# A change to a kernel

A Trainium2 kernel in Tile. Each change is traced through the code before it is run; then its result is given, and at the end why.

## The inputs

From the reference program:

~~~python
D_MODEL = 1024
BATCH = 1
SEQ = 1024
DEPTH = 1
CHUNK = 64
QBLK = 128
N_MIXERS = 4
N_MEM = 256
ATT_HEADS = 16
ATT_HD = D_MODEL // ATT_HEADS
ML_HEADS = 4
ML_DK = D_MODEL // 2 // ML_HEADS
ML_DV = D_MODEL // ML_HEADS
GLA_HEADS = 4
GLA_DK = D_MODEL // 2 // GLA_HEADS
GLA_DV = D_MODEL // GLA_HEADS
GLA_RANK = 16
GLA_TAU = 16.0
XA_HEADS = 4
XA_HD = D_MODEL // XA_HEADS
D_FF = 2816
CONV_W = 3
DN_ALPHA = (2.0 * DEPTH) ** 0.25
DN_BETA = (8.0 * DEPTH) ** -0.25
LN_EPS = 1e-5
RMS_EPS = 1e-6
FOX_F_BIAS = 2.0
ML_F_BIAS = 3.0
SB_IN = 3 * D_MODEL
FOX_IN = 3 * D_MODEL + ATT_HEADS
ML_WIDTHS = [ML_HEADS * ML_DK, ML_HEADS * ML_DK, ML_HEADS * ML_DV, ML_HEADS * ML_DV, ML_HEADS, ML_HEADS]
GLA_WIDTHS = [GLA_HEADS * GLA_DK, GLA_HEADS * GLA_DK, GLA_HEADS * GLA_DV, GLA_HEADS * GLA_DV, GLA_RANK]
kernel_name = 'hybrid_sb_fox_mlstm_gla_trunk'
F32 = jnp.float32
_drawn_inputs = setup_inputs
def setup_inputs(seed: int = 0) -> dict:
    key = jax.random.key(seed)
    ks = iter(jax.random.split(key, 32))
    D = D_MODEL
    n_occ = [len(range(m, DEPTH, N_MIXERS)) for m in range(N_MIXERS)]
    nrm = lambda shape, s: jax.random.normal(next(ks), shape, F32) * s
    return {
        'x': jax.random.normal(next(ks), (BATCH, SEQ, D), F32),
        'mem': jax.random.normal(next(ks), (BATCH, N_MEM, D), F32),
        'ln_g': 1.0 + nrm((DEPTH, 3, D), 0.02),
        'ln_b': nrm((DEPTH, 3, D), 0.02),
        'mix_wo': _dense(next(ks), (DEPTH, D, D), D, DN_BETA),
        'sb_win': _dense(next(ks), (n_occ[0], D, SB_IN), D),
        'fox_win': _dense(next(ks), (n_occ[1], D, FOX_IN), D),
        'fox_bf': FOX_F_BIAS + nrm((n_occ[1], ATT_HEADS), 0.1),
        'ml_win': _dense(next(ks), (n_occ[2], D, sum(ML_WIDTHS)), D),
        'ml_bi': nrm((n_occ[2], ML_HEADS), 0.1),
        'ml_bf': ML_F_BIAS + nrm((n_occ[2], ML_HEADS), 0.1),
        'gla_win': _dense(next(ks), (n_occ[3], D, sum(GLA_WIDTHS)), D),
        'gla_wa2': _dense(next(ks), (n_occ[3], GLA_RANK, GLA_HEADS * GLA_DK), GLA_RANK),
        'gla_ba': nrm((n_occ[3], GLA_HEADS * GLA_DK), 0.1),
        'gla_norm_g': 1.0 + nrm((n_occ[3], GLA_DV), 0.02),
        'xa_wq': _dense(next(ks), (DEPTH, D, D), D),
        'xa_wkv': _dense(next(ks), (DEPTH, D, 2 * D), D),
        'xa_wo': _dense(next(ks), (DEPTH, D, D), D, DN_BETA),
        'ffn_up': _dense(next(ks), (DEPTH, D, 2 * D_FF), D),
        'ffn_conv': _dense(next(ks), (DEPTH, CONV_W, 1, 2 * D_FF), CONV_W),
        'ffn_conv_b': nrm((DEPTH, 2 * D_FF), 0.02),
        'ffn_down': _dense(next(ks), (DEPTH, D_FF, D), D_FF, DN_BETA),
    }
def setup_inputs(seed=0):
    import zlib
    import numpy as np
    out = dict(_drawn_inputs(seed))
    spreads = {}
    factors = {'ffn_conv_b': 6.444}
    for name, (base, spread) in spreads.items():
        noise = np.random.default_rng([zlib.crc32(name.encode()), seed]).standard_normal(out[name].shape)
        drawn = base * np.exp(spread * noise) if base else spread * noise
        out[name] = __import__('jax').numpy.asarray(drawn.astype(out[name].dtype))
    for name, factor in factors.items():
        out[name] = (out[name] * factor).astype(out[name].dtype)
    return out
~~~

## The kernel

This version passes the check below. Parts that the changes do not touch are left out, as marked.

~~~python
from contextlib import ExitStack
import numpy as np
import concourse.bass as bass
import concourse.tile as tile
import concourse.bacc as bacc
from concourse import mybir
from concourse.bass_utils import run_bass_kernel_spmd
from concourse.masks import make_identity
F32 = mybir.dt.float32
R = mybir.dt.float32r
AF = mybir.ActivationFunctionType
ALU = mybir.AluOpType
AX = mybir.AxisListType
PSUM = bass.MemoryType.PSUM
DRAM = bass.MemoryType.DRAM
P = 128
D = 1024
T = 1024
KT = D // P
NTB = T // P
H = 16
M = 256
XH = 4
NFF = 22
ALPHA = 2.0 ** 0.25
EPS = 1e-5
def trunk(ctx, tc, out, xT, xn, memT, wqk, wv, wo, xq, xk, xv, xo, up, cw, dn, lng, lnb):
    nc = tc.nc
    pool = tc.tile_pool
    const = ctx.enter_context(pool(name="const", bufs=1))
    wrawp = ctx.enter_context(pool(name="wraw", bufs=2))
    whlp = ctx.enter_context(pool(name="whl", bufs=2))
    smallp = ctx.enter_context(pool(name="small", bufs=4))
    ps = ctx.enter_context(pool(name="ps", bufs=1, space=PSUM))
    dram = ctx.enter_context(pool(name="dram", bufs=1, space=DRAM))
    ident = const.tile([P, P], F32, name="ident")
    make_identity(nc, ident)
    mhalf = const.tile([P, 1], F32, name="mhalf")
    nc.vector.memset(mhalf, -0.5)
    o_d = [dram.tile([P, KT, P], F32, name=f"o_d{i}") for i in range(NTB)]
    o2_d = [[dram.tile([P, n, P], F32, name=f"o2_d{i}_{n}") for n in (6, 2)] for i in range(NTB)]
    km_d = [dram.tile([P, M], F32, name=f"km_d{i}") for i in range(KT)]
    vm_d = dram.tile([P, 2, D], F32, name="vm_d")
    h1_d = [dram.tile([P, D], F32, name=f"h1_d{i}") for i in range(NTB)]
    h2_d = [dram.tile([P, D], F32, name=f"h2_d{i}") for i in range(NTB)]
    def acc_tile(shape=(P, 512), name="acc"):
        return ps.tile(list(shape), F32, name=name, tag="acc", bufs=2)
    def pv_tile(shape=(P, 512), name="pv"):
        return ps.tile(list(shape), F32, name=name, tag="pv", bufs=2)
    def z_tile(shape=(P, 512), name="z"):
        return ps.tile(list(shape), F32, name=name, tag="z", bufs=2)
    def tp_tile(shape=(P, 512), name="tp"):
        return ps.tile(list(shape), F32, name=name, tag="tp", bufs=2)
    def split(src, hi, lo, eng_hi="act", eng_lo="dve"):
        if eng_hi == "act":
            nc.scalar.copy(out=hi, in_=src)
        elif eng_hi == "dve":
            nc.vector.tensor_copy(out=hi, in_=src)
        else:
            nc.gpsimd.tensor_scalar(out=hi, in0=src, scalar1=1.0, scalar2=0.0, op0=ALU.mult, op1=ALU.add)
        if eng_lo == "dve":
            nc.vector.tensor_tensor(out=lo, in0=src, in1=hi.bitcast(F32), op=ALU.subtract)
        else:
            nc.gpsimd.tensor_tensor(out=lo, in0=src, in1=hi.bitcast(F32), op=ALU.subtract)
    def load_w(src, eng_hi="pool", eng_lo="pool", dst=None, raw=None):
        if raw is None:
            raw = wrawp.tile([P, 1024], F32, name="wraw")
        nc.sync.dma_start(out=raw, in_=src)
        if dst is None:
            hl = whlp.tile([P, 2, 1024], R, name="whl")
        else:
            hl = dst
        split(raw, hl[:, 0], hl[:, 1], eng_hi, eng_lo)
        return hl
    def mm3(o, lh, ll, rh, rl, first, last):
        nc.tensor.matmul(o, lhsT=lh, rhs=rh, start=first, stop=False)
        nc.tensor.matmul(o, lhsT=lh, rhs=rl, start=False, stop=False)
        nc.tensor.matmul(o, lhsT=ll, rhs=rh, start=False, stop=last)
    xTc = ExitStack()
    xTp = xTc.enter_context(pool(name="xTp", bufs=1, side="right"))
    att_c = ExitStack()
    att = att_c.enter_context(pool(name="att", bufs=1))
    att2 = att_c.enter_context(pool(name="att2", bufs=1))
    att3_c = ExitStack()
    att3 = att3_c.enter_context(pool(name="att3", bufs=1))
    xh = xTp.tile([P, KT, T], R, name="xh")
    xl = xTp.tile([P, KT, T], R, name="xl")
    def halves():
        return ((n, slice(512 * n, 512 * n + 512)) for n in range(2))
    def qk_tiles(h):
        return [(att2 if h % 2 else att3).tile([P, T], R, name=f"{n}{h % 2}") for n in ("q1", "q2", "k1")]
    def evacuate(acc, n=512):
        pj = att.tile([P, 512], F32, name="pj", bufs=3)
        nc.scalar.copy(out=pj[:, :n], in_=acc)
        return pj[:, :n]
    def qk_out(qk, acc, ns):
        q1, q2, k1 = qk
        pj = evacuate(acc)
        for dst, r in ((q1, slice(0, 64)), (k1, slice(64, 128))):
            nc.scalar.copy(out=dst[r, ns], in_=pj[r])
        nc.gpsimd.tensor_tensor(out=q1[64:128, ns], in0=pj[0:64], in1=q1[0:64, ns].bitcast(F32), op=ALU.subtract)
        nc.gpsimd.tensor_tensor(out=k1[0:64, ns], in0=pj[64:128], in1=k1[64:128, ns].bitcast(F32), op=ALU.subtract)
        nc.sync.dma_start(out=q2[0:64, ns].bitcast(F32), in_=q1[64:128, ns].bitcast(F32))
        nc.sync.dma_start(out=q2[64:128, ns].bitcast(F32), in_=q1[0:64, ns].bitcast(F32))
    def v_out(pair, acc, n):
        vst, vend = pair
        vT = att.tile([P, 514], F32, name="vT", bufs=2)
# ... lines 108 to 111 left out
        nc.scalar.copy(out=vT[:, 2:514], in_=acc)
        nc.scalar.copy(out=vend[:, 4 * n:4 * n + 4], in_=vT[:, 129:514:P])
        dv = att.tile([P, 512], F32, name="pj", bufs=3)
# ... lines 115 to 120 left out
    CHUNK = 512
    def proj_part(w, acc, kt, ns):
        mm3(acc, w[:, 0, kt], w[:, 1, kt], xh[:, kt, ns], xl[:, kt, ns], kt == 0, kt == KT - 1)
    def weights(src):
        raw = wrawp.tile([P, 1024], F32, name="wraw")
        nc.sync.dma_start(out=raw, in_=src)
        hl = whlp.tile([P, 2, 1024], R, name="whl")
        for c in range(0, 1024, CHUNK):
            split(raw[:, c:c + CHUNK], hl[:, 0, c:c + CHUNK], hl[:, 1, c:c + CHUNK], "pool", "pool")
        return hl.rearrange("p a (k m) -> p a k m", k=KT)
    def vst_tile(pr):
        p = att2 if pr % 2 else att3
        return p.tile([P, KT, 2, 128], R, name=f"vst{pr % 2}"), p.tile([P, NTB], F32, name=f"vend{pr % 2}")
    heads = {}
    pairs = {}
# ... lines 136 to 159 left out
    def z_piece(h, i, sig):
        q1, q2, k1 = heads[h]
        tb = slice(P * i, P * i + P)
        S = P * (i + 1)
# ... lines 164 to 173 left out
    def t_piece(sigs, d, b0):
        last = b0 == 2 * d
        slots = [(b0, 0), (b0, 1)] + ([(b0 + 1, 1)] if last else [(b0 + 1, 0), (b0 + 1, 1)])
        wT = att.tile([P, 2, 4, P], R, name="wT", bufs=4)
        tp = tp_tile((P, 4, P))
        for k, (j, u) in enumerate(slots):
            nc.tensor.transpose(out=tp[:, k], in_=sigs[2 * d + u][:, P * j:P * j + P], identity=ident)
        k = len(slots)
        split(tp[:, :k], wT[:, 0, :k], wT[:, 1, :k])
        return wT
    def pv_piece(h, d, b0, wT, pv):
        vst, hh = pairs[h // 2][0], h % 2
        for j in (b0, b0 + 1):
            last = j == 2 * d + 1
            sl = slice(2, 3) if last else slice(2 * (j - b0), 2 * (j - b0) + 2)
            o = pv[:, int(last):]
            if last:
                nc.tensor.matmul(o[0:64], lhsT=vst[:, j, hh, 0:64], rhs=wT[:, 1, sl], start=False, stop=False)
            nc.tensor.matmul(o, lhsT=vst[:, j, hh], rhs=wT[:, 0, sl], start=j == 0, stop=last)
            if not last:
                nc.tensor.matmul(o[0:64], lhsT=vst[:, j, hh, 0:64], rhs=wT[:, 1, sl], start=False, stop=False)
    def o_piece(h, d, pv):
        r = slice(64 * (h % 2), 64 * (h % 2) + 64)
        if h % 2 == 0 and d == 3:
            state["oT"] = att.tile([P, NTB, P], F32, name="oT", bufs=2)
        vend = pairs[h // 2][1]
        t1 = att.tile([P, 2, P], F32, name="pv1", bufs=2)
# ... lines 201 to 207 left out
    ATT_PE = 0.109 * 36 * 2 + 0.218 * 20
    LEAD = -5
    LAG = 3
    def attention(others):
        seq = [(h, q) for h in range(H) for q in (((3, 0), (2, 1)) if h < H - 1 else ((2, 1), (0, 3)))]
        clock = {"t": 0.0, "n": 0}
        pend = []
        def spend(dt):
            clock["t"] += dt
            if clock["t"] > (H - 1) * ATT_PE:
                return
            while clock["n"] < LEAD + 24 * clock["t"] / ATT_PE:
                clock["n"] += 1
                next(others, None)
        def z_steps(h, quad, sigs):
            while h not in ready:
                next(others)
                clock["n"] += 1
            sig = att.tile([P, 18 * P], F32, name="sig", bufs=2)
            c = 0
            for d in quad:
                for i in (2 * d, 2 * d + 1):
                    sigs[i] = sig[:, c:c + P * (i + 1)]
                    c += P * (i + 1)
                    z_piece(h, i, sigs[i])
                    yield 0.109 * (i + 1)
        def flush():
            h, d, b0, wT, pv = pend.pop(0)
            pv_piece(h, d, b0, wT, pv)
            if b0 == 2 * d:
                o_piece(h, d, pv)
            return 0.436
        def t_steps(h, quad, sigs):
            for d in quad:
                pv = None
                for b0 in range(0, 2 * d + 2, 2):
                    wT = t_piece(sigs, d, b0)
                    yield 0.109 * (4 if b0 < 2 * d else 3)
                    if pv is None:
                        pv = pv_tile((P, 2, P), name="pv")
                    pend.append((h, d, b0, wT, pv))
                    if len(pend) > LAG:
                        yield flush()
# ... lines 251 to 275 left out
    wts = []
    def mem_steps():
        mp = mem_c.enter_context(pool(name="memp", bufs=1, side="right", reuse_waits="tile"))
        wop = mem_c.enter_context(pool(name="wop", bufs=1, side="right", reuse_waits="tile"))
        state["rp"] = mem_c.enter_context(pool(name="rp", bufs=2, side="right", reuse_waits="tile"))
        mh = mp.tile([P, KT, M], R, name="mh")
        ml = mp.tile([P, KT, M], R, name="ml")
        for k4 in range(2):
            mraw = wrawp.tile([P, 4, M], F32, name="wraw")
# ... lines 285 to 287 left out
        for n, ns in halves():
            accs = [acc_tile(name="vacc") for m in range(2)]
            for k2 in range(KT // 2):
                w = load_w(xv[n, k2], "act", "pool", raw=mp.tile([P, 1024], F32, name="xraw", bufs=2)).rearrange("p a (k m) -> p a k m", k=2)
# ... lines 292 to 299 left out
        for dq in range(KT):
            w = load_w(xk[dq], "pool", "pool", raw=mp.tile([P, 1024], F32, name="xraw", bufs=2)).rearrange("p a (k m) -> p a k m", k=KT)
            wts.append(load_w(wo[dq], "act", "dve", wop.tile([P, 2, D], R, name=f"wo{dq}")))
# ... lines 303 to 308 left out
    def other_steps():
        yield from proj_steps()
        xTc.close()
        while not state["att3 done"]:
            yield
        att3_c.close()
        yield from mem_steps()
    heads[0], heads[1], pairs[0], pairs[1] = qk_tiles(0), qk_tiles(1), vst_tile(0), vst_tile(1)
    w0, wv0 = [], []
    for k2 in range(KT // 2):
        for src, lst in ((wqk[0], w0), (wv[0], wv0)):
            cs = slice(2 * P * k2, 2 * P * k2 + 2 * P)
            if k2 == 0:
                lst += [wrawp.tile([P, 1024], F32, name="wraw"), whlp.tile([P, 2, 1024], R, name="whl")]
            nc.sync.dma_start(out=lst[0][:, cs], in_=src[:, cs])
            split(lst[0][:, cs], lst[1][:, 0, cs], lst[1][:, 1, cs], "pool", "pool")
        for kt in (2 * k2, 2 * k2 + 1):
            xr = att.tile([P, 18 * P], F32, name="sig", bufs=2)
# ... lines 327 to 336 left out
    for n, ns in halves():
        qk_out(heads[0], accs[n], ns)
    for n, ns in halves():
# ... lines 340 to 343 left out
    for _ in others:
        pass
    def load_ln(p, n):
        g = p.tile([P, D], F32, name="lng", bufs=1)
        b = p.tile([P, D], F32, name="lnb", bufs=1)
        nc.sync.dma_start(out=g, in_=lng[n:n + 1].broadcast_to([P, D]))
        nc.sync.dma_start(out=b, in_=lnb[n:n + 1].broadcast_to([P, D]))
        return g, b
    def layer_norm(r, g, b, spread=False):
        st = smallp.tile([P, 2, 6], F32, name="st")
        for c in range(2):
            nc.vector.bn_stats(out=st[:, c], in_=r[c])
        mv = smallp.tile([P, 2], F32, name="mv")
        nc.vector.bn_aggr(out=mv, in_=st)
        rs = smallp.tile([P, 1], F32, name="rs")
        nc.vector.tensor_scalar(out=rs, in0=mv[:, 1:2], scalar1=EPS, scalar2=None, op0=ALU.add)
        nc.gpsimd.tensor_tensor(out=rs, in0=rs, in1=mhalf, op=ALU.pow)
        if spread:
            nm = smallp.tile([P, 1], F32, name="nm")
            nc.vector.scalar_tensor_tensor(out=nm, in0=mv[:, 0:1], scalar=-1.0, in1=rs, op0=ALU.mult, op1=ALU.mult)
            for c in range(2):
                cs = slice(512 * c, 512 * c + 512)
                nc.scalar.activation(out=r[c], in_=r[c], func=AF.Identity, scale=rs, bias=nm)
                nc.gpsimd.tensor_tensor(out=r[c], in0=r[c], in1=g[:, cs], op=ALU.mult)
                nc.vector.tensor_tensor(out=r[c], in0=r[c], in1=b[:, cs], op=ALU.add)
            return
        for c in range(2):
            cs = slice(512 * c, 512 * c + 512)
            nc.vector.scalar_tensor_tensor(out=r[c], in0=r[c], scalar=mv[:, 0:1], in1=g[:, cs],
                                           op0=ALU.subtract, op1=ALU.mult)
            nc.vector.scalar_tensor_tensor(out=r[c], in0=r[c], scalar=rs, in1=b[:, cs],
                                           op0=ALU.mult, op1=ALU.add)
    def out_ln(k, i, src, wts, res, rp, gb, dst_d, evac):
        ob = wrawp.tile([P, KT, P], F32, name="wraw")
        obhl = whlp.tile([P, 2, KT, P], R, name="whl")
        k0 = 0
        for part in src[i] if isinstance(src[i], list) else [src[i]]:
            ks = slice(k0, k0 + part.shape[1])
            k0 = ks.stop
            (nc.sync if src is o2_d and ks.start else nc.scalar).dma_start(out=ob[:, ks], in_=part)
            split(ob[:, ks], obhl[:, 0, ks], obhl[:, 1, ks])
        r = [rp.tile([P, 512], F32, name=f"r{n}") for n in range(2)]
        for n in range(2):
            nc.scalar.dma_start(out=r[n], in_=res[i][:, 512 * n:512 * n + 512])
        accs = [(pv_tile if k % 2 else acc_tile)(name="yacc") for n in range(2)]
        for kt in range(KT):
            for n in range(2):
                ns = slice(512 * n, 512 * n + 512)
                mm3(accs[n], obhl[:, 0, kt], obhl[:, 1, kt], wts[kt][:, 0, ns], wts[kt][:, 1, ns],
                    kt == 0, kt == KT - 1)
        for n in range(2):
            nc.vector.scalar_tensor_tensor(out=r[n], in0=r[n], scalar=ALPHA, in1=accs[n],
                                           op0=ALU.mult, op1=ALU.add)
        layer_norm(r, *gb)
        for c in range(2):
            nc.sync.dma_start(out=dst_d[i][:, 512 * c:512 * c + 512], in_=r[c])
            tp = tp_tile((P, 4, P))
            for b in range(4):
                nc.tensor.transpose(out=tp[:, b], in_=r[c][:, P * b:P * b + P], identity=ident)
            evac(i, c, tp)
    att_c.close()
    h1c = ExitStack()
    h1p = h1c.enter_context(pool(name="h1p", bufs=1, reuse_waits="tile"))
    h1h = h1p.tile([P, KT, T], R, name="h1h")
    h1l = h1p.tile([P, KT, T], R, name="h1l")
    def h1_evac(i, c, tp):
        split(tp, h1h[:, 4 * c:4 * c + 4, P * i:P * i + P], h1l[:, 4 * c:4 * c + 4, P * i:P * i + P])
    with ExitStack() as c1:
        lnp = c1.enter_context(pool(name="ln1", bufs=1, side="right", reuse_waits="tile"))
        gb = load_ln(lnp, 0)
        for k, i in enumerate((4, 5, 2, 3, 0, 1, 6, 7)):
            out_ln(k, i, o_d, wts, xn, state["rp"], gb, h1_d, h1_evac)
    mem_c.close()
    wo2c = ExitStack()
    wo2p = wo2c.enter_context(pool(name="wo2p", bufs=1, side="right", reuse_waits="tile"))
    wts2 = [wo2p.tile([P, 2, D], R, name=f"wo2{kt}") for kt in range(KT)]
    with ExitStack() as c2:
        xp = c2.enter_context(pool(name="xp", bufs=2, side="right", reuse_waits="tile"))
        for hd in range(XH):
            kraw = xp.tile([P, 2, M], F32, name="kraw", bufs=1)
            for d in range(2):
                nc.sync.dma_start(out=kraw[:, d], in_=km_d[2 * hd + d])
            vraw = xp.tile([P, 2, M], F32, name="vraw", bufs=1)
            nc.sync.dma_start(out=vraw, in_=vm_d[:, :, M * hd:M * hd + M])
            kh = xp.tile([P, 2, 2, M], R, name="kh", bufs=1)
            vh = xp.tile([P, 2, 2, M], R, name="vh", bufs=1)
# ... lines 430 to 435 left out
            for th in range(2):
                ts = slice(512 * th, 512 * th + 512)
                q2 = xp.tile([P, 2, 2, 512], R, name="q2T")
# ... lines 439 to 444 left out
                pT = xp.tile([P, 2, 2, 512], R, name="pT")
                for b in range(4):
# ... lines 447 to 450 left out
                    nm = smallp.tile([P, 1], F32, name="nm")
                    nc.vector.reduce_max(out=nm, in_=s, axis=AX.X)
                    nc.vector.tensor_scalar(out=nm, in0=nm, scalar1=-1.0 / 16.0, scalar2=None, op0=ALU.mult)
                    p = xp.tile([P, M], F32, name="p", bufs=4)
                    sm = smallp.tile([P, 1], F32, name="sm")
                    nc.scalar.activation(out=p, in_=s, func=AF.Exp, bias=nm, scale=1.0 / 16.0, accum_out=sm)
                    nc.vector.reciprocal(out=sm, in_=sm)
                    nc.vector.tensor_scalar(out=p, in0=p, scalar1=sm, scalar2=None, op0=ALU.mult)
                    tp = tp_tile((P, 2, P), name="tpp")
                    for m in range(2):
                        nc.tensor.transpose(out=tp[:, m], in_=p[:, P * m:P * m + P], identity=ident)
                    split(tp, pT[:, 0, :, bs], pT[:, 1, :, bs])
                for d in range(2):
                    acc = pv_tile(name="o2acc")
                    for m in range(2):
                        vs = slice(P * d, P * d + P)
                        mm3(acc, vh[:, 0, m, vs], vh[:, 1, m, vs], pT[:, 0, m], pT[:, 1, m], m == 0, m == 1)
                    o2 = xp.tile([P, 4, P], F32, name="o2")
                    nc.scalar.copy(out=o2, in_=acc.rearrange("p (a b) -> p a b", a=4))
                    for b in range(4):
                        dst = o2_d[4 * th + b][hd == XH - 1]
                        nc.sync.dma_start(out=dst[:, (2 * hd + d) % 6], in_=o2[:, b])
    h1c.close()
    b4c = ExitStack()
    b4p = b4c.enter_context(pool(name="b4p", bufs=1, reuse_waits="tile"))
    bs = {n: b4p.tile([P, 2, 4, 512], R, name=f"b_{n}") for n in ("11", "21-11", "22", "12-22")}
    h2c = ExitStack()
    h2p = h2c.enter_context(pool(name="h2p", bufs=1, reuse_waits="tile"))
    h2f = h2p.tile([P, KT, T], F32, name="h2f")
    def h2_evac(i, c, tp):
        th, cs = i // 4, slice(P * (i % 4), P * (i % 4) + P)
        ts = slice(P * i, P * i + P)
        nc.scalar.copy(out=h2f[:, 4 * c:4 * c + 4, ts], in_=tp)
        if c == th:
            d = bs[("11", "22")[th]]
            split(h2f[:, 4 * c:4 * c + 4, ts], d[:, 0, :, cs], d[:, 1, :, cs])
        if c == 1:
            d = bs[("21-11", "12-22")[th]]
            t = lnp.tile([P, 4, P], F32, name="bt", bufs=2)
            x, y = h2f[:, 0:4, ts], h2f[:, 4:8, ts]
            x, y = (x, y) if th else (y, x)
            (nc.vector if i >= NTB - 2 else nc.gpsimd).tensor_tensor(out=t, in0=x, in1=y, op=ALU.subtract)
            split(t, d[:, 0, :, cs], d[:, 1, :, cs])
    def up_raw(c, raws=None):
        if raws is None:
            raw = wrawp.tile([P, 1024], F32, name="wraw")
            nc.sync.dma_start(out=raw, in_=up[c])
            return raw[:, 0:512], raw[:, 512:1024]
        for n in range(2):
            nc.sync.dma_start(out=raws[n], in_=up[c][:, 512 * n:512 * n + 512])
        return raws
    def first_operands(a21, a22, t):
        first = whlp.tile([P, 2, 2, 512], R, name="whl")
        split(a22, first[:, 0, 0], first[:, 0, 1], "act", "pool")
        nc.vector.tensor_tensor(out=t, in0=a21, in1=a22, op=ALU.add)
        split(t, first[:, 1, 0], first[:, 1, 1], "act", "pool")
        return first
    with ExitStack() as c3:
        lnp = c3.enter_context(pool(name="ln2", bufs=1, side="right", reuse_waits="tile"))
        rp = c3.enter_context(pool(name="rp2", bufs=2, side="right", reuse_waits="tile"))
        gb = load_ln(lnp, 1)
        early = []
        for i in range(NTB):
            out_ln(i, i, o2_d, wts2, h1_d, rp, gb, h2_d, h2_evac)
        for ch in (0, NFF):
            raws = [rp.tile([P, 512], F32, name=f"r{n}") for n in range(2)] if early else None
            t = lnp.tile([P, 512], F32, name="wt0", bufs=1)
            early.append(first_operands(*up_raw(ch + 1, raws), t))
    wo2c.close()
    e1c = ExitStack()
    b3p = e1c.enter_context(pool(name="b3p", bufs=1, side="right", reuse_waits="tile"))
    bs.update({n: b3p.tile([P, 2, 4, 512], R, name=f"b_{n}") for n in ("11+22", "11+12", "21+22")})
    e1a = e1c.enter_context(pool(name="e1a", bufs=1, side="right", reuse_waits="tile"))
    def operands(ch):
        a21, a22 = up_raw(ch + 1)
        first = early.pop(0) if early else first_operands(a21, a22, e1a.tile([P, 512], F32, name="wt", bufs=3))
        a11, a12 = up_raw(ch)
        ops = {"22": first[:, 0], "21+22": first[:, 1]}
        for n, x, y, op in (("11", a11, None, None), ("11+12", a11, a12, ALU.add), ("11+22", a11, a22, ALU.add),
                            ("21-11", a21, a11, ALU.subtract), ("12-22", a12, a22, ALU.subtract)):
            d = ops[n] = e1a.tile([P, 2, 512], R, name="ws", bufs=5)
            if y is not None:
                t = e1a.tile([P, 512], F32, name="wt", bufs=3)
                nc.vector.tensor_tensor(out=t, in0=x, in1=y, op=op)
                x = t
            split(x, d[:, 0], d[:, 1], "act", "pool")
        return {n: d.rearrange("p a (k m) -> p a k m", k=4) for n, d in ops.items()}
    def product(o, a, b, first, last):
        for k in range(4):
            mm3(o, a[:, 0, k], a[:, 1, k], b[:, 0, k], b[:, 1, k], first and k == 0, last and k == 3)
    first_ops = operands(0)
    for n, (x, y) in {"11+22": ((0, 0), (1, 1)), "11+12": ((0, 0), (0, 1)), "21+22": ((1, 0), (1, 1))}.items():
        for k in range(4):
            t = e1a.tile([P, 512], F32, name="wt", bufs=3)
            x_, y_ = (h2f[:, 4 * c + k, 512 * th:512 * th + 512] for c, th in (x, y))
            (nc.vector if k < 2 else nc.gpsimd).tensor_tensor(out=t, in0=x_, in1=y_, op=ALU.add)
            split(t, bs[n][:, 0, k], bs[n][:, 1, k])
    h2c.close()
    e1b = e1c.enter_context(pool(name="e1b", bufs=1, side="right", reuse_waits="tile"))
    cws = e1b.tile([P, 2 * NFF, 4], F32, name="cws")
    nc.sync.dma_start(out=cws, in_=cw)
    us = [e1b.tile([P, T + 2], F32, name=f"u{i}") for i in range(4)]
    for u in us:
        nc.vector.memset(u[:, 0:2], 0.0)
    def up_pair(ch, ops, ua, ub):
        h0, h1 = slice(2, 514), slice(514, 1026)
        def saved(o):
            t = e1a.tile([P, 512], F32, name="ms", bufs=4)
            nc.scalar.copy(out=t, in_=o)
            return t
        def combine(out, x, y, op=ALU.add):
            nc.vector.tensor_tensor(out=out, in0=x, in1=y, op=op)
        p = z_tile(name="m4")
        product(p, ops["22"], bs["21-11"], True, True)
        s4 = saved(p)
        q = z_tile(name="m2")
        product(q, ops["21+22"], bs["11"], True, True)
        combine(ub[:, h0], q, s4)
        r = acc_tile(name="m3")
        product(r, ops["11"], bs["12-22"], True, True)
        s3 = saved(r)
        s = pv_tile(name="m5")
        product(s, ops["11+12"], bs["22"], True, True)
        combine(ua[:, h1], s, s3)
        t = tp_tile(name="m1")
        product(t, ops["11+22"], bs["11+22"], True, True)
        combine(s3, t, s3)
        combine(s4, t, s4)
        combine(s3, s3, q, ALU.subtract)
        combine(s4, s4, s, ALU.subtract)
        q = acc_tile(name="m6")
        product(q, ops["21-11"], bs["11+12"], True, True)
        combine(ub[:, h1], q, s3)
        s = pv_tile(name="m7")
        product(s, ops["12-22"], bs["21+22"], True, True)
        combine(ua[:, h0], s, s4)
    def conv(u, ch, cv):
        for th in range(2):
            ts = slice(512 * th, 512 * th + 512)
            nc.scalar.activation(out=cv[:, ts], in_=u[:, 2 + 512 * th:514 + 512 * th], func=AF.Identity,
                                 scale=cws[:, ch, 2:3], bias=cws[:, ch, 3:4])
            for tap in range(2):
                nc.vector.scalar_tensor_tensor(out=cv[:, ts], in0=u[:, tap + 512 * th:tap + 512 * th + 512],
                                               scalar=cws[:, ch, tap:tap + 1], in1=cv[:, ts],
                                               op0=ALU.mult, op1=ALU.add)
    g_d = [dram.tile([P, T], F32, name=f"g_d{j}") for j in range(NFF)]
    for j in range(0, NFF, 2):
        gate = []
        for half in range(2):
            ch = j + NFF * half
            up_pair(ch, operands(ch) if ch else first_ops, *us[2 * half:2 * half + 2])
            for c in range(2):
                cv = e1b.tile([P, T], F32, name=f"cv{2 * half + c}")
                conv(us[2 * half + c], ch + c, cv)
                if half == 0:
                    nc.scalar.activation(out=cv, in_=cv, func=AF.Gelu_apprx_tanh)
                    gate.append(cv)
                else:
                    nc.vector.tensor_tensor(out=cv, in0=gate[c], in1=cv, op=ALU.mult)
                    nc.sync.dma_start(out=g_d[j + c], in_=cv)
    e1c.close()
    b4c.close()
    NH = NFF // 2
    plans = {1: (("11", "22", ALU.add), ("11", "22", ALU.add)),
             2: (("21", "22", ALU.add), ("11",)),
             3: (("11",), ("12", "22", ALU.subtract)),
             4: (("22",), ("21", "11", ALU.subtract)),
             5: (("11", "12", ALU.add), ("22",)),
             6: (("21", "11", ALU.subtract), ("11", "12", ALU.add)),
             7: (("12", "22", ALU.subtract), ("21", "22", ALU.add))}
    with ExitStack() as c4:
        ea = c4.enter_context(pool(name="ea", bufs=1, reuse_waits="tile"))
        ep = c4.enter_context(pool(name="ep", bufs=1, reuse_waits="tile"))
        g_raw = {}
        def g_block(n, kt):
            th, kh = int(n[0]) - 1, int(n[1]) - 1
            if (n, kt) not in g_raw:
                if n == "21":
                    t = ea.tile([P, 512], F32, name="g21", bufs=NH + 2)
                elif n == "11":
                    if kt % 2 == 0:
                        g_raw["pair"] = ep.tile([P, 2, 512], F32, name="g11", bufs=6)
                    t = g_raw["pair"][:, kt % 2]
                else:
                    t = (ea if n == "22" and kt < 4 else ep).tile([P, 512], F32, name=f"g{n}_{kt}")
# ... lines 636 to 639 left out
        def w_blocks(ns, kt):
            ts = {}
            for n in ns:
                if n == "22":
# ... lines 644 to 646 left out
                    t = w_kept[kt] = ea.tile([P, 512], F32, name="g21", bufs=NH + 2)
                else:
                    if not w_free:
                        pair = wrawp.tile([P, 2, 512], F32, name="wraw")
# ... lines 651 to 656 left out
        def operand(plan, blocks, d, lo):
            x = blocks[plan[0]]
            if len(plan) > 1:
                t = ea.tile([P, 512], F32, name="sum", bufs=4)
                nc.vector.tensor_tensor(out=t, in0=x, in1=blocks[plan[1]], op=plan[2])
                x = t
            split(x, d[:, 0], d[:, 1], "act", lo)
        def operands2(ms, kt, a, w):
            need = [sorted({n for m in ms for n in plans[m][s] if isinstance(n, str)}) for s in range(2)]
            gs, ws = {n: g_block(n, kt) for n in need[0]}, w_blocks(need[1], kt)
            for k, m in enumerate(ms):
                operand(plans[m][0], gs, a[k], "dve")
                operand(plans[m][1], ws, w[k], "pool")
        def rows(n):
            th, nh = int(n[0]) - 1, int(n[1]) - 1
            return [(4 * th + b, slice(512 * nh, 512 * nh + 512)) for b in range(4)]
        rs = [ep.tile([P, D], F32, name=f"y{i}") for i in range(NTB)]
        quarters = {n: [rs[i][:, ns] for i, ns in rows(n)] for n in ("11", "12", "21", "22")}
        def residual(n, b):
            i, ns = rows(n)[b]
            t = ea.tile([P, 512], F32, name="sum", bufs=4)
            nc.sync.dma_start(out=t, in_=h2_d[i][:, ns])
            return t
        def plus(n, b, x, y, op=ALU.add, scale=None, eng=None):
            if scale is None:
                (eng or nc.vector).tensor_tensor(out=quarters[n][b], in0=x, in1=y, op=op)
            else:
                nc.vector.scalar_tensor_tensor(out=quarters[n][b], in0=x, scalar=scale, in1=y, op0=ALU.mult, op1=op)
        def finish(i):
            layer_norm((rs[i][:, 0:512], rs[i][:, 512:1024]), *gb, spread=i in (0, 1, 4, 6))
            for n in range(2):
                ns = slice(512 * n, 512 * n + 512)
                (nc.scalar if n else nc.sync).dma_start(out=out[i, :, ns], in_=rs[i][:, ns])
        def down(y, b, a, w, kt):
            bb = slice(P * b, P * b + P)
            mm3(y[b], a[:, 0, bb], a[:, 1, bb], w[:, 0], w[:, 1], kt == 0, kt == NH - 1)
        def operand_tiles():
            a = ea.tile([P, 2, 2, 512], R, name="aop", bufs=3)
            w = whlp.tile([P, 2, 2, 512], R, name="whl")
            return (a[:, 0], a[:, 1]), (w[:, 0], w[:, 1])
        c11, c12, c21, c22 = (quarters[n] for n in ("11", "12", "21", "22"))
        banks = [acc_tile, acc_tile, pv_tile, pv_tile, z_tile, z_tile, tp_tile, tp_tile]
        for ms in ((2, 4), (6, 1)):
# ... lines 700 to 714 left out
            for b in range(4):
# ... lines 716 to 718 left out
                else:
                    t = ep.tile([P, 512], F32, name="h2r", bufs=4)
# ... lines 721 to 724 left out
        gb = load_ln(ep, 2)
        LATE = 4
        LN_AT = [(5, 2), (5, 6), (5, 10), (7, 3)]
        for n, m in enumerate((3, 5, 7)):
            y = [f(name="y") for f in banks[4 * (n % 2):4 * (n % 2) + 4]]
            late = []
            for kt in range(NH):
# ... lines 732 to 735 left out
                else:
                    if kt == NH - 2:
                        a = ea.tile([P, 2, 2, 512], R, name="aop", bufs=3)
                    at = a[:, kt - NH + 2] if kt >= NH - 2 else ep.tile([P, 2, 512], R, name="g11", bufs=6)
                    wt = ep.tile([P, 2, 512], R, name="g11", bufs=6)
# ... lines 741 to 753 left out
            for b in range(4):
# ... lines 755 to 759 left out
                elif m == 5:
                    t = ep.tile([P, 512], F32, name="h2r", bufs=4)
# ... lines 762 to 767 left out
def kernel(**inputs):
# ... lines 769 to 772 left out
    def cols(w, m):
        n = w.shape[1] // m
        return w.reshape(KT, P, n, m).transpose(2, 1, 0, 3)
# ... lines 776 to 795 left out
    aps = {k: nc.dram_tensor(f"in_{k}", v.shape, F32, kind="ExternalInput").ap() for k, v in arrays.items()}
    out = nc.dram_tensor("out_0_dram", (NTB, P, D), F32, kind="ExternalOutput").ap()
# ... lines 798 to 802 left out
~~~

## The check

Each version is built for the chip and then run in the instruction-level simulator with its race detector on. The run must end, and the outputs must be finite and agree with the reference within bounds. A version can fail by a data race, a semaphore race, a deadlock, NaN or inf, wrong values, a read of memory that it has not written, or a refusal by the build. The simulator fills memory that was never written with NaN and refuses most reads of bytes that still belong to an earlier tile. Tile gives a tile its slot at its first write; tiles of one tag take their slots in the order in which the code first writes them, while other ready work may be reordered; a deadlock over slots is found when the kernel is built.

## Change 1, to the kernel above

~~~diff
--- before.py
+++ after.py
@@ -72,10 +72,10 @@
             hl = dst
         split(raw, hl[:, 0], hl[:, 1], eng_hi, eng_lo)
         return hl
-    def mm3(o, lh, ll, rh, rl, first, last):
-        nc.tensor.matmul(o, lhsT=lh, rhs=rh, start=first, stop=False)
-        nc.tensor.matmul(o, lhsT=lh, rhs=rl, start=False, stop=False)
-        nc.tensor.matmul(o, lhsT=ll, rhs=rh, start=False, stop=last)
+    def mm3(o, lh, ll, rh, rl, first, last, more=False):
+        nc.tensor.matmul(o, lhsT=lh, rhs=rh, start=first, stop=False, skip_group_check=more)
+        nc.tensor.matmul(o, lhsT=lh, rhs=rl, start=False, stop=False, skip_group_check=more)
+        nc.tensor.matmul(o, lhsT=ll, rhs=rh, start=False, stop=last, skip_group_check=more)
     xTc = ExitStack()
     xTp = xTc.enter_context(pool(name="xTp", bufs=1, side="right"))
     att_c = ExitStack()
@@ -373,7 +373,7 @@
                                            op0=ALU.subtract, op1=ALU.mult)
             nc.vector.scalar_tensor_tensor(out=r[c], in0=r[c], scalar=rs, in1=b[:, cs],
                                            op0=ALU.mult, op1=ALU.add)
-    def out_ln(k, i, src, wts, res, rp, gb, dst_d, evac):
+    def out_ln(k, i, src, wts, res, rp, gb, dst_d, evac, meanwhile=None):
         ob = wrawp.tile([P, KT, P], F32, name="wraw")
         obhl = whlp.tile([P, 2, KT, P], R, name="whl")
         k0 = 0
@@ -391,6 +391,8 @@
                 ns = slice(512 * n, 512 * n + 512)
                 mm3(accs[n], obhl[:, 0, kt], obhl[:, 1, kt], wts[kt][:, 0, ns], wts[kt][:, 1, ns],
                     kt == 0, kt == KT - 1)
+        if meanwhile:
+            meanwhile()
         for n in range(2):
             nc.vector.scalar_tensor_tensor(out=r[n], in0=r[n], scalar=ALPHA, in1=accs[n],
                                            op0=ALU.mult, op1=ALU.add)
@@ -473,7 +475,7 @@
     h1c.close()
     b4c = ExitStack()
     b4p = b4c.enter_context(pool(name="b4p", bufs=1, reuse_waits="tile"))
-    bs = {n: b4p.tile([P, 2, 4, 512], R, name=f"b_{n}") for n in ("11", "21-11", "22", "12-22")}
+    bs = {n: b4p.tile([P, 2, 4, 512], R, name=f"b_{n}") for n in ("11", "21", "22", "t3")}
     h2c = ExitStack()
     h2p = h2c.enter_context(pool(name="h2p", bufs=1, reuse_waits="tile"))
     h2f = h2p.tile([P, KT, T], F32, name="h2f")
@@ -481,70 +483,104 @@
         th, cs = i // 4, slice(P * (i % 4), P * (i % 4) + P)
         ts = slice(P * i, P * i + P)
         nc.scalar.copy(out=h2f[:, 4 * c:4 * c + 4, ts], in_=tp)
-        if c == th:
-            d = bs[("11", "22")[th]]
+        if th == 0 or c == 1:
+            d = bs["22" if th else ("11", "21")[c]]
             split(h2f[:, 4 * c:4 * c + 4, ts], d[:, 0, :, cs], d[:, 1, :, cs])
-        if c == 1:
-            d = bs[("21-11", "12-22")[th]]
+        if th == 1 and c == 1:
+            d = bs["t3"]
             t = lnp.tile([P, 4, P], F32, name="bt", bufs=2)
-            x, y = h2f[:, 0:4, ts], h2f[:, 4:8, ts]
-            x, y = (x, y) if th else (y, x)
-            (nc.vector if i >= NTB - 2 else nc.gpsimd).tensor_tensor(out=t, in0=x, in1=y, op=ALU.subtract)
+            (nc.vector if i >= NTB - 2 else nc.gpsimd).tensor_tensor(
+                out=t, in0=h2f[:, 4:8, ts], in1=h2f[:, 0:4, ts], op=ALU.subtract)
             split(t, d[:, 0, :, cs], d[:, 1, :, cs])
-    def up_raw(c, raws=None):
-        if raws is None:
-            raw = wrawp.tile([P, 1024], F32, name="wraw")
-            nc.sync.dma_start(out=raw, in_=up[c])
-            return raw[:, 0:512], raw[:, 512:1024]
-        for n in range(2):
-            nc.sync.dma_start(out=raws[n], in_=up[c][:, 512 * n:512 * n + 512])
-        return raws
-    def first_operands(a21, a22, t):
-        first = whlp.tile([P, 2, 2, 512], R, name="whl")
-        split(a22, first[:, 0, 0], first[:, 0, 1], "act", "pool")
-        nc.vector.tensor_tensor(out=t, in0=a21, in1=a22, op=ALU.add)
-        split(t, first[:, 1, 0], first[:, 1, 1], "act", "pool")
-        return first
+    e1c = ExitStack()
+    e1 = {}
+    def ksplit(d):
+        return d.rearrange("p a (k m) -> p a k m", k=4)
+    class Pair:
+        def __init__(self, p):
+            self.ch, self.half, self.j = seq[p]
+            self.ops, self.sums, self.raws = {}, {}, {}
+        def block(self, n):
+            c = int(n[0]) - 1
+            if c not in self.raws:
+                self.raws[c] = (e1["a"].tile([P, 1024], F32, name="wr", bufs=2) if c else
+                                wrawp.tile([P, 1024], F32, name="wraw"))
+                nc.sync.dma_start(out=self.raws[c], in_=up[self.ch + c])
+            f = int(n[1]) - 1
+            return self.raws[c][:, 512 * f:512 * f + 512]
+        def sum(self, n):
+            if n[0] != "s":
+                return self.block(n)
+            if n not in self.sums:
+                x, y, op = {"s1": ("21", "22", ALU.add), "s2": ("s1", "11", ALU.subtract),
+                            "s3": ("11", "21", ALU.subtract), "s4": ("12", "s2", ALU.subtract)}[n]
+                x, y = self.sum(x), self.sum(y)
+                t = self.sums[n] = e1["a"].tile([P, 512], F32, name="wt", bufs=3)
+                nc.vector.tensor_tensor(out=t, in0=x, in1=y, op=op)
+            return self.sums[n]
+        def factor(self, *ns):
+            for n in ns:
+                if n == "11":
+                    self.block("11")
+                    w = whlp.tile([P, 2, 1024], R, name="whl")
+                    split(self.raws[0], w[:, 0], w[:, 1], "act", "pool")
+                    self.ops["11"], self.ops["12"] = ksplit(w[:, :, 0:512]), ksplit(w[:, :, 512:1024])
+                else:
+                    x = self.sum(n)
+                    d = e1["a"].tile([P, 2, 512], R, name="ws", bufs=4)
+                    split(x, d[:, 0], d[:, 1], "act", "pool" if n in ("22", "s3") else "dve")
+                    self.ops[n] = ksplit(d)
+        def product(self, bank, n, b, first):
+            w, x = self.ops[n], bs[b]
+            for k in range(4):
+                mm3(bank, w[:, 0, k], w[:, 1, k], x[:, 0, k], x[:, 1, k], first and k == 0, k == 3, not first)
+    seq = [(j + NFF * half, half, j) for j in range(0, NFF, 2) for half in range(2)]
+    H0, H1 = slice(2, 514), slice(514, 1026)
+    def combine(out, x, y, op=ALU.add):
+        nc.vector.tensor_tensor(out=out, in0=x, in1=y, op=op)
+    def new_ms():
+        return e1["a"].tile([P, 512], F32, name="ms", bufs=4)
+    def saved(o):
+        t = new_ms()
+        nc.scalar.copy(out=t, in_=o)
+        return t
+    def early1(w):
+        w.factor("11")
+        w.a = z_tile(name="ma")
+        w.product(w.a, "11", "11", True)
+        w.s1 = saved(w.a)
+        w.product(w.a, "12", "21", False)
+    def early2(w):
+        w.factor("s3", "s4")
+        w.sums.clear()
+        w.c, w.b = pv_tile(name="mc"), acc_tile(name="mb")
+        w.product(w.c, "s4", "22", True)
+        w.d = saved(w.c)
+        w.product(w.b, "s3", "t3", True)
+        combine(w.d, w.d, w.b, ALU.subtract)
+    pairs = [Pair(p) for p in range(len(seq))]
+    def first_products():
+        wo2c.close()
+        e1["a"] = e1c.enter_context(pool(name="e1a", bufs=1, side="right", reuse_waits="tile"))
+        for p in range(2):
+            early1(pairs[p])
     with ExitStack() as c3:
-        lnp = c3.enter_context(pool(name="ln2", bufs=1, side="right", reuse_waits="tile"))
-        rp = c3.enter_context(pool(name="rp2", bufs=2, side="right", reuse_waits="tile"))
+        lnp = c3.enter_context(pool(name="ln2", bufs=1, reuse_waits="tile"))
+        rp = c3.enter_context(pool(name="rp2", bufs=2, reuse_waits="tile"))
         gb = load_ln(lnp, 1)
-        early = []
         for i in range(NTB):
-            out_ln(i, i, o2_d, wts2, h1_d, rp, gb, h2_d, h2_evac)
-        for ch in (0, NFF):
-            raws = [rp.tile([P, 512], F32, name=f"r{n}") for n in range(2)] if early else None
-            t = lnp.tile([P, 512], F32, name="wt0", bufs=1)
-            early.append(first_operands(*up_raw(ch + 1, raws), t))
-    wo2c.close()
-    e1c = ExitStack()
+            out_ln(i, i, o2_d, wts2, h1_d, rp, gb, h2_d, h2_evac, first_products if i == NTB - 1 else None)
     b3p = e1c.enter_context(pool(name="b3p", bufs=1, side="right", reuse_waits="tile"))
-    bs.update({n: b3p.tile([P, 2, 4, 512], R, name=f"b_{n}") for n in ("11+22", "11+12", "21+22")})
-    e1a = e1c.enter_context(pool(name="e1a", bufs=1, side="right", reuse_waits="tile"))
-    def operands(ch):
-        a21, a22 = up_raw(ch + 1)
-        first = early.pop(0) if early else first_operands(a21, a22, e1a.tile([P, 512], F32, name="wt", bufs=3))
-        a11, a12 = up_raw(ch)
-        ops = {"22": first[:, 0], "21+22": first[:, 1]}
-        for n, x, y, op in (("11", a11, None, None), ("11+12", a11, a12, ALU.add), ("11+22", a11, a22, ALU.add),
-                            ("21-11", a21, a11, ALU.subtract), ("12-22", a12, a22, ALU.subtract)):
-            d = ops[n] = e1a.tile([P, 2, 512], R, name="ws", bufs=5)
-            if y is not None:
-                t = e1a.tile([P, 512], F32, name="wt", bufs=3)
-                nc.vector.tensor_tensor(out=t, in0=x, in1=y, op=op)
-                x = t
-            split(x, d[:, 0], d[:, 1], "act", "pool")
-        return {n: d.rearrange("p a (k m) -> p a k m", k=4) for n, d in ops.items()}
-    def product(o, a, b, first, last):
-        for k in range(4):
-            mm3(o, a[:, 0, k], a[:, 1, k], b[:, 0, k], b[:, 1, k], first and k == 0, last and k == 3)
-    first_ops = operands(0)
-    for n, (x, y) in {"11+22": ((0, 0), (1, 1)), "11+12": ((0, 0), (0, 1)), "21+22": ((1, 0), (1, 1))}.items():
-        for k in range(4):
-            t = e1a.tile([P, 512], F32, name="wt", bufs=3)
-            x_, y_ = (h2f[:, 4 * c + k, 512 * th:512 * th + 512] for c, th in (x, y))
-            (nc.vector if k < 2 else nc.gpsimd).tensor_tensor(out=t, in0=x_, in1=y_, op=ALU.add)
-            split(t, bs[n][:, 0, k], bs[n][:, 1, k])
+    bs.update({n: b3p.tile([P, 2, 4, 512], R, name=f"b_{n}") for n in ("t2", "t1", "t4")})
+    for p in range(2):
+        early2(pairs[p])
+    for k in range(4):
+        lo, hi = (slice(512 * th, 512 * th + 512) for th in range(2))
+        b11, b21, b12, b22 = h2f[:, k, lo], h2f[:, 4 + k, lo], h2f[:, k, hi], h2f[:, 4 + k, hi]
+        ts = [e1["a"].tile([P, 512], F32, name="wt", bufs=3) for _ in range(3)]
+        for t, n, x, y in ((ts[0], "t1", b12, b11), (ts[1], "t2", b22, ts[0]), (ts[2], "t4", b21, ts[1])):
+            nc.vector.tensor_tensor(out=t, in0=x, in1=y, op=ALU.subtract)
+            split(t, bs[n][:, 0, k], bs[n][:, 1, k], "act", "pool" if n == "t4" else "dve")
     h2c.close()
     e1b = e1c.enter_context(pool(name="e1b", bufs=1, side="right", reuse_waits="tile"))
     cws = e1b.tile([P, 2 * NFF, 4], F32, name="cws")
@@ -552,62 +588,78 @@
     us = [e1b.tile([P, T + 2], F32, name=f"u{i}") for i in range(4)]
     for u in us:
         nc.vector.memset(u[:, 0:2], 0.0)
-    def up_pair(ch, ops, ua, ub):
-        h0, h1 = slice(2, 514), slice(514, 1026)
-        def saved(o):
-            t = e1a.tile([P, 512], F32, name="ms", bufs=4)
-            nc.scalar.copy(out=t, in_=o)
-            return t
-        def combine(out, x, y, op=ALU.add):
-            nc.vector.tensor_tensor(out=out, in0=x, in1=y, op=op)
-        p = z_tile(name="m4")
-        product(p, ops["22"], bs["21-11"], True, True)
-        s4 = saved(p)
-        q = z_tile(name="m2")
-        product(q, ops["21+22"], bs["11"], True, True)
-        combine(ub[:, h0], q, s4)
-        r = acc_tile(name="m3")
-        product(r, ops["11"], bs["12-22"], True, True)
-        s3 = saved(r)
-        s = pv_tile(name="m5")
-        product(s, ops["11+12"], bs["22"], True, True)
-        combine(ua[:, h1], s, s3)
-        t = tp_tile(name="m1")
-        product(t, ops["11+22"], bs["11+22"], True, True)
-        combine(s3, t, s3)
-        combine(s4, t, s4)
-        combine(s3, s3, q, ALU.subtract)
-        combine(s4, s4, s, ALU.subtract)
-        q = acc_tile(name="m6")
-        product(q, ops["21-11"], bs["11+12"], True, True)
-        combine(ub[:, h1], q, s3)
-        s = pv_tile(name="m7")
-        product(s, ops["12-22"], bs["21+22"], True, True)
-        combine(ua[:, h0], s, s4)
+    g_d = [dram.tile([P, T], F32, name=f"g_d{j}") for j in range(NFF)]
+    gate = [None, None]
     def conv(u, ch, cv):
-        for th in range(2):
-            ts = slice(512 * th, 512 * th + 512)
-            nc.scalar.activation(out=cv[:, ts], in_=u[:, 2 + 512 * th:514 + 512 * th], func=AF.Identity,
-                                 scale=cws[:, ch, 2:3], bias=cws[:, ch, 3:4])
-            for tap in range(2):
-                nc.vector.scalar_tensor_tensor(out=cv[:, ts], in0=u[:, tap + 512 * th:tap + 512 * th + 512],
-                                               scalar=cws[:, ch, tap:tap + 1], in1=cv[:, ts],
-                                               op0=ALU.mult, op1=ALU.add)
-    g_d = [dram.tile([P, T], F32, name=f"g_d{j}") for j in range(NFF)]
-    for j in range(0, NFF, 2):
-        gate = []
-        for half in range(2):
-            ch = j + NFF * half
-            up_pair(ch, operands(ch) if ch else first_ops, *us[2 * half:2 * half + 2])
-            for c in range(2):
-                cv = e1b.tile([P, T], F32, name=f"cv{2 * half + c}")
-                conv(us[2 * half + c], ch + c, cv)
-                if half == 0:
-                    nc.scalar.activation(out=cv, in_=cv, func=AF.Gelu_apprx_tanh)
-                    gate.append(cv)
-                else:
-                    nc.vector.tensor_tensor(out=cv, in0=gate[c], in1=cv, op=ALU.mult)
-                    nc.sync.dma_start(out=g_d[j + c], in_=cv)
+        nc.scalar.activation(out=cv, in_=u[:, 2:2 + T], func=AF.Identity, scale=cws[:, ch, 2:3], bias=cws[:, ch, 3:4])
+        for tap in range(2):
+            nc.vector.scalar_tensor_tensor(out=cv, in0=u[:, tap:tap + T], scalar=cws[:, ch, tap:tap + 1], in1=cv,
+                                           op0=ALU.mult, op1=ALU.add)
+    def gated(w, c):
+        cv = e1b.tile([P, T], F32, name="cv" if w.half else f"gate{c}")
+        conv(us[2 * w.half + c], w.ch + c, cv)
+        if w.half == 0:
+            nc.scalar.activation(out=cv, in_=cv, func=AF.Gelu_apprx_tanh)
+            gate[c] = cv
+        else:
+            nc.vector.tensor_tensor(out=gate[c], in0=gate[c], in1=cv, op=ALU.mult)
+            nc.sync.dma_start(out=g_d[w.j + c], in_=gate[c])
+    def late(w):
+        ua, ub = us[2 * w.half:2 * w.half + 2]
+        w.factor("s2", "s1", "22")
+        nc.scalar.copy(out=ua[:, H0], in_=w.a)
+        w.product(w.b, "s2", "t2", False)
+        combine(ub[:, H1], w.b, w.s1)
+        c = pv_tile(name="mc")
+        w.product(c, "s1", "t1", True)
+        combine(ub[:, H1], c, ub[:, H1])
+        combine(ua[:, H1], ub[:, H1], w.d)
+        w.product(w.b, "22", "t4", False)
+        combine(ub[:, H0], w.b, w.s1)
+        for c in range(2):
+            gated(w, c)
+    def stage1(w):
+        w.a, w.b = z_tile(name="ma"), acc_tile(name="mb")
+        w.product(w.a, "11", "11", True)
+        w.s1 = saved(w.a)
+        w.product(w.b, "s2", "t2", True)
+        w.u2 = new_ms()
+        combine(w.u2, w.b, w.s1)
+        w.factor("s3", "22")
+    def stage2(w, nxt):
+        ua, ub = us[2 * w.half:2 * w.half + 2]
+        w.c = pv_tile(name="mc")
+        w.product(w.c, "s1", "t1", True)
+        nxt and nxt.factor("11")
+        w.product(w.a, "12", "21", False)
+        nc.scalar.copy(out=ua[:, H0], in_=w.a)
+        w.factor("s4")
+        w.product(w.b, "s3", "t3", False)
+        combine(ub[:, H1], w.b, w.s1)
+        combine(ub[:, H1], w.c, ub[:, H1])
+    def stage3(w):
+        ua, ub = us[2 * w.half:2 * w.half + 2]
+        w.product(w.b, "22", "t4", False)
+        combine(ub[:, H0], w.b, w.s1)
+        w.product(w.c, "s4", "22", False)
+        combine(ua[:, H1], w.c, w.u2)
+        for c in (1, 0):
+            gated(w, c)
+    late(pairs[0])
+    late(pairs[1])
+    pairs[2].factor("11", "s2", "s1")
+    stage1(pairs[2])
+    for p in range(2, len(seq) - 1):
+        w, nxt = pairs[p:p + 2]
+        stage2(w, nxt)
+        if p + 1 < len(seq) - 1:
+            nxt.factor("s2", "s1")
+            stage1(nxt)
+        else:
+            early1(nxt)
+        stage3(w)
+    early2(pairs[-1])
+    late(pairs[-1])
     e1c.close()
     b4c.close()
     NH = NFF // 2
~~~

### Trace

1. Hunks in order.
- `mm3` gains `more`, passed on as `skip_group_check`.
- `out_ln` gains `meanwhile`, called after its matmuls.
- `bs` holds "11","21","22","t3" instead of "11","21-11","22","12-22". `h2_evac` fills the new names.
- `up_raw`, `first_operands`, `operands` and `product` become class `Pair`. Tags are `wr` (2), `wt` (3), `ws` (4, was 5), `ms` (4), `wraw` and `whl`.
- `early1`, `early2` and `first_products` are new. `first_products` closes `wo2c` and opens `e1a` inside the last `out_ln`. `ln2` and `rp2` move to the left side.
- `b3p` holds "t2","t1","t4".
- `up_pair` becomes `late`, `stage1`, `stage2`, `stage3`. `conv` is 1024 wide. Tiles are `gate0`, `gate1` and one `cv`.

2. Algebra of the steady state. Weights: s1=21+22, s2=s1-11, s3=11-21, s4=12-s2. Activations: t1=b12-b11, t2=b22-t1, t3=b22-b12, t4=b21-t2. `stage1` gives a=P1 (11·b11), s1 copy=P1, b=P6 (s2·t2), u2=P1+P6. `stage2` gives c=P5 (s1·t1), a=P1+P2, which goes to `ua[:, H0]`, and b=P6+P7, so `ub[:, H1]`=P1+P6+P7+P5, which is C22. `stage3` adds A22·(b21-t2) to b, so `ub[:, H0]` = U3 minus the usual P4, which is C21. It adds P3 to c, so `ua[:, H1]`=P5+P3+P1+P6, which is C12. All four match; the sign of t4 is absorbed.

3. Algebra of `early2` and `late`: d=P3-P7; b=P7, then P7+P6. `ub[:, H1]`=P1+P6+P7, then +P5. `combine(ua[:, H1], ub[:, H1], w.d)` gives P1+P6+P5+P3. Correct. b then takes t4 for C21, and `ua[:, H0]` copies a=P1+P2.

4. Does an accumulation after a stopped group add or overwrite? `first and k == 0` sets start only for the first product of each bank. The Trainium skill's PSUM page says that the last flag has no effect and that bits stay set until the next first matmul over that bank. Each tag has its own bank tiles, so no other start falls in between: w.a is started by "11", w.b by "s2" (or "s3" in `early2`), and w.c by "s1". `late` uses a fresh `mc` with True. Reads such as `saved(w.a)` between products are synchronised partial reads, which that page allows. The reopening matmuls carry `skip_group_check=True` through `not first`.

5. Who writes the `bs` names first? For i=0..3, c=0 writes "11" and c=1 writes "21". For i=4..7, c=1 writes "22" and "t3" at columns 128·(i%4). `early1` runs before `h2_evac(7)` is traced. Does it read something unfinished? It reads only "11" and "21", complete after i=3. `early2` reads "22" and "t3" after all of c3. "t1","t2","t4" are written for k=0..3 before `late`. Closed.

6. Is `wo2c.close()` inside `out_ln` too early? The last reads of `wts[kt]` are the matmuls just above `if meanwhile:`. The pools are on opposite sides: left ends h2p, ln2, rp2, and right had only wo2p. c3 closes rp2 and then ln2, then h2c closes, each from the top of its side. The right side opens e1a, b3p, e1b. Order holds.

7. Space in bytes per partition. The base is ident and mhalf 544, wraw 8192, whl 16384, small (64+4·32)·4=768, in all 25888. The peak after c3 is 25888 + b4p 65536 + h2p 32768 + e1a (wr 8192, ws 16384, wt 6144, ms 8192 = 38912) + b3p 49152 = 212256. The limit is about 208 KiB. Left-out lines may add small tiles, so compare the old norm phase: 25888+65536+32768+ln2 14336+rp2 8192+wo2p 65536 = 212256, the same number under the same shared pools. It fits if the old one did. The new norm phase is 210208. After h2p closes, e1b is cws 704 + us 4·4128 + three 4096 = 29504, for a total of 208992.

8. `wraw`/`whl` at the hand-over. Pair 0 takes the slots of i=6; pair 1 takes those of `ob` and `obhl` of i=7, freed by the split and the traced matmuls. Neither needs later work. PSUM: `ma` uses both z slots. `early2` takes pv after the i=7 accumulators are read, and both acc slots. Pair 2 takes z and acc after `late(pairs[0])` has read them.

9. `early2` on `wt`: first written in the order s3, s1, s2, s4. s4 needs a free slot, and the s3 split and the s2 subtraction, the last read of s1, both precede it. `w.sums.clear()` makes `late` recompute s1 and s2, so no dead sum is read. `ms`: s1 of pairs 0 and 1, then d of both, exactly four. Pair 2's s1 and u2 need two of these four freed; all are last read in `late`. `late`'s `ws` slots were last read by earlier products.

10. Steady `wt`, pair w: first written in the order s1, s2, s3, s4; s4 needs a free slot (s1 was split). Next pair: s1, s2, s3, s4 in the same order, each on a free slot. Cached s2 survives until s4. `wr` and `wraw` of w-1 have no reader left when nxt loads: its "22" split and its s4 are earlier in the code.

11. Steady `ws`, pair w: first written in the order s2, s1, s3, 22, s4, on four slots. Next: s2, s1, s3, 22 in the same order, each on a free slot. Here nxt's s3 can take the slot of nxt's s2, last read in `stage1(nxt)`, but nxt's 22 then meets w's 22 and s4, whose last readers are `w.product(w.b, "22", "t4", False)` and the c product in `stage3(w)`, written after `stage1(nxt)`. Is it a cycle? The first product needs w's ready operand, t4 and w.b, last read by stage 2's combine, and nothing of nxt's 22. The c product, which reads w's s4, likewise needs nothing of nxt's 22. `stage1(nxt)`'s own matmuls use only "11" and s2. The stage 3 work is ready and may be scheduled ahead of the waiting split, and slots of the tag are still first written in order. No cycle, though it leans on reordering.

12. Same overlap for other tags: `ms` holds s1,u2 for w and nxt, four. z and acc hold w and nxt, two each; `mc` of nxt is a second pv slot. The third pair waits only for stage 3 of w, which precedes it.

13. Last trip, p=20: `stage2` calls `nxt.factor("11")` and `early1(nxt)` factors it again. The second `whl` tile can take the first one's slot, free after its split, or pair 20's slot, whose "12" product is already in stage 2. Redundant and equal. Pair 21 then goes through `early2` and `late`; its d and s1 fit `ms`.

14. Operands: each `combine` has at most one PSUM input; Pool touches SBUF only. `us` columns 0:2 stay zero, and `u[:, tap:tap + T]` ends within 1026. `gate[c]` is written by the even pair before the odd one, and the next `gate{c}` waits for the DMA. Rebinding `pairs` follows attention, and `late = []` follows the last call of `late`.

15. Forecast: a pass. The riskiest point is the `ws` slot inversion of step 11, closed by `w.product(w.b, "22", "t4", False)` depending on nothing in nxt's 22. Next come the tight but unchanged space peak and the reopened groups.

Verdict before the run: it passes the check (chance of passing: 82 in 100).

### Result

The version passed the check. It also gave the right result on a Trainium2 chip.

## Why change 1 passed

A near version deadlocked:

~~~text
DeadlockException: Deadlock detected!
Tile wr_9512 (needed by I-9513, InstDMACopy from kernel.py::508) is waiting for a slot of tag 'wr' (without tag= or offset=, a tile's tag is its name) of pool 'e1a' (bufs=2); all of that tag's slots are held by wr_9209, wr_9254.
Tile wraw_9575 (needed by I-9576, InstDMACopy from kernel.py::508) is waiting for a slot of tag 'wraw' (without tag= or offset=, a tile's tag is its name) of pool 'wraw' (bufs=2); all of that tag's slots are held by wraw_9135, wraw_9507.
[cut]
~~~

From that version to this one:

~~~diff
--- before.py
+++ after.py
@@ -552,5 +552,6 @@
         w.product(w.a, "12", "21", False)
     def early2(w):
-        w.factor("s4", "s3")
+        w.factor("s3", "s4")
+        w.sums.clear()
         w.c, w.b = pv_tile(name="mc"), acc_tile(name="mb")
         w.product(w.c, "s4", "22", True)
~~~

The easiest place to break is `early2`, run for two pairs before either `late`. `s4` builds on `s2`, which builds on `s1`, and all sums share tag `wt` with bufs=3. `w.sums.clear()` drops the cached tiles, so `w.factor("s2", "s1", "22")` in `late` recomputes both sums and the old ones end inside `early2`.

The near version lacks that line. Pair 0's `s1` and `s2` then stay readable until `late(pairs[0])` and pin two of the three slots. Pair 1 needs `s1`, `s2` and `s4` at once and finds one slot. `late(pairs[0])` cannot free the pins: its `ws` tiles come in code order after pair 1's `s4` and `s3` operands, which need pair 1's sums. That is the cycle. The first-write order of a tag, a stated rule of the check, decides it.

The printed message names only `wr` and `wraw`; its rest is cut, so `wt` is derived. `wr_9209` and `wr_9254` are likely pairs 0 and 1, held for their "22" split in `late`. `wraw_9135` is likely pair 1's, held by its unfinished `s2`, `s4` and `s3`.

The order "s3", "s4" is probably not the cure by itself: without the clear, `s1` and `s2` stay pinned either way (not run).

The trace in hindsight. The forecast was right. Step 9 decided it: it gave the `wt` order and saw that `w.sums.clear()` makes `late` recompute. It gave the purpose as "so no dead sum is read"; the real purpose is to stop the cached sums from holding slots across both `early2` calls, since a tile still to be read is held, not dead. It also counted pair 0 alone and did not test two pairs against three slots. Step 4 says that `w.c` is started by "s1"; in `early2` it is started by `w.product(w.c, "s4", "22", True)`, which changes nothing in its conclusion. The 212256-byte peak recounts against about 208 KiB. The pass settles the open doubts of steps 4, 7 and 11 for this build and run: reopened groups, space with small left-out tiles, and the `ws` inversion that leans on reordering. The correct chip result supports the reopened accumulation there too.

To carry over. When a change caches tiles of a rotating tag and reads them in a later stage, count the slots pinned by every item that passes the early stage first, and check whether the releasing reads need tiles of another tag that come later in code order.
